# A change to a kernel

A Trainium2 kernel in raw Bass. Each change is traced through the code before it is run; then its result is given, and at the end why.

## The inputs

From the reference program:

~~~python
D_MODEL = 2048
BATCH = 1
SEQ = 512
DEPTH = 2
GRID_W = 64
CTX_LEN = 256
D_MIX = D_MODEL
D_CONV = D_MIX // 4
D_ATTN = D_MIX // 2
D_POOL = D_MIX // 4
N_HEADS = 8
V_DIM = D_ATTN // N_HEADS
QK_DIM = V_DIM // 2
ATTN_SCALE = QK_DIM ** -0.5
Q_BLOCK = 128
CONV_W = 3
POOL_WINDOWS = (2, 4, 8, 16)
N_POOL_GROUPS = 4
POOL_GROUP = D_POOL // N_POOL_GROUPS
ROPE_THETA = 10000.0
LN_EPS = 1e-5
RMS_EPS = 1e-5
DEEPNORM_ALPHA = (2 * DEPTH) ** 0.25
DEEPNORM_BETA = (8 * DEPTH) ** -0.25
SPLIT_SIZES = (D_CONV, D_CONV, D_CONV, D_CONV, D_ATTN, D_ATTN, D_ATTN, D_ATTN, D_POOL, D_POOL)
SPLIT_POINTS = tuple(int(s) for s in np.cumsum(SPLIT_SIZES)[:-1])
D_IN = sum(SPLIT_SIZES)
ATT_K_OFF = 4 * D_CONV + D_ATTN
ATT_V_END = 4 * D_CONV + 3 * D_ATTN
DEPTH_2 = 1
D_MIX_2 = D_MODEL
HEAD_DIM = 64
D_ATTN_2 = D_MIX_2 // 2
D_CONV_2 = D_MIX_2 - D_ATTN_2
N_Q_HEADS = D_ATTN_2 // HEAD_DIM
N_KV_HEADS = 4
GQA_GROUP = N_Q_HEADS // N_KV_HEADS
D_KV = N_KV_HEADS * HEAD_DIM
def setup_inputs(seed=0):
    out = dict(first_inputs(seed))
    for name, value in second_inputs(seed + 1).items():
        if name != "x":
            out[name + "_2"] = value
    return out
def setup_inputs(seed=0):
    import zlib
    import numpy as np
    out = dict(_drawn_inputs(seed))
    spreads = {}
    factors = {'ctx': 4.619,
     'b_mod': 6.473,
     'lam_q1': 8.0,
     'lam_k1': 8.0,
     'lam_q2': 8.0,
     'lam_k2': 8.0,
     'subln_g': 52.34,
     'pool_scale': 58.128,
     'sinks_2': 21.111,
     'rel_bias_2': 3.016}
    for name, (base, spread) in spreads.items():
        noise = np.random.default_rng([zlib.crc32(name.encode()), seed]).standard_normal(out[name].shape)
        drawn = base * np.exp(spread * noise) if base else spread * noise
        out[name] = __import__('jax').numpy.asarray(drawn.astype(out[name].dtype))
    for name, factor in factors.items():
        out[name] = (out[name] * factor).astype(out[name].dtype)
    return out
~~~

## The kernel

This version passes the check below. Parts that the changes do not touch are left out, as marked.

~~~python
import math
from contextlib import ExitStack
import numpy as np
import concourse.bass as bass
from concourse import mybir
F32 = mybir.dt.float32
F32R = mybir.dt.float32r
ALU = mybir.AluOpType
ACT = mybir.ActivationFunctionType
AX_X = mybir.AxisListType.X
P = 128
D = 2048
KT = D // P
SEQ, CTX = 512, 256
# ... lines 15 to 25 left out
MC = 512
MOD_KT = 2
MOD_TILES = KT // MOD_KT
MOD_COLS = MC // P
# ... lines 30 to 46 left out
TILE0 = {}
_at = 0
for _n, _i, _t in STREAM:
    TILE0[_n] = _at
# ... lines 51 to 63 left out
MOD_LAYER = (0, 0, 1, 1, 2)
class At:
# ... lines 66 to 74 left out
    def odd(self):
# ... lines 76 to 86 left out
def build(nc, A, out):
    with ExitStack() as ctx:
# ... lines 89 to 111 left out
        work = sb("work", 4608)
# ... lines 113 to 126 left out
        acc = [psum(f"acc{n}", 512) for n in range(2)]
        S = psum("S", 2048)
        pv = psum("pv", 512)
# ... lines 130 to 137 left out
        POOLW = 2096
# ... lines 139 to 153 left out
        tile_done = sem("tile_done", 2)
# ... lines 155 to 173 left out
        dve_phase = sem("dve_phase")
        conv_done = sem("conv_done", 1)
        box_ready = sem("box_ready")
        box_mm = sem("box_mm")
# ... lines 178 to 224 left out
        pool_done = sem("pool_done", 1)
# ... lines 226 to 228 left out
        def shown(s, n):
            n = (n if isinstance(n, At) else At(n)) + credits[id(s)]
            assert n.c > 0 or n.k, "a wait for nothing"
            return n.val
# ... lines 233 to 248 left out
        def part(c, k, T=SEQ):
# ... lines 250 to 255 left out
        def loop(eng, first, last, body):
            with eng.Fori(first, last) as i:
                body(i)
        PASS = {"c": 0, "a": 1, "b": 2}
        TOK = {"c": CTX, "a": SEQ, "b": SEQ}
        N0 = {"c": 0, "a": 2 * N_HEADS, "b": 2 * N_HEADS + 4 * N_HEADS}
        H_AT = {"c.h": 0, "c.y": 16, "a.h": 32, "a.y": 48, "kv1": 64, "b.h": 80, "b.y": 96, "g.h": 112,
                "pw": 128, "g.y": 136}
        DVE_PHASES = ["setup", "cconv", "chead", "cpool", "cout", "aconv", "ahead", "apool", "aout", "kv1",
                      "bconv", "bhead", "bpool", "bout", "kv2", "attn2", "pw", "out2"]
# ... lines 266 to 271 left out
        def after(phase):
            return DVE_PHASES.index(phase) + 1
        def j_at(phase, i, p=0):
            t = {n: t for n, _, t in STREAM}[phase]
            return At(TILE0[phase] + p, t, i)
        def a_at(phase, i, p=0):
            if phase == "pw":
                return At(TILE0["pw"] + p, 4, i)
            return j_at(phase, i, p) + (4 if phase == "out2" else 0)
        def chunk_at(phase, i, p=0):
# ... lines 282 to 284 left out
        def _(sp):
            def load(j, src):
                sp.wait_ge(lo_done, shown(lo_done, j - 1))
                sp.dma_start(raw[:, j.odd * D:(j.odd + 1) * D], src).then_inc(raw_landed[j.odd], 16)
            def stream(phase, w, t0):
                n_iter, tiles = {n: (i, t) for n, i, t in STREAM}[phase]
                def body(i):
                    for p in range(tiles):
                        load(j_at(phase, i, p), w[bass.ds(i * tiles + (t0 + p), 1)])
# ... lines 294 to 304 left out
            for c in "ca":
                for phase, t0 in (("conv", 0), ("head", 16), ("pool", 48), ("out", 56)):
                    stream(c + phase, w0, t0)
            def kv(i):
                for p, t in ((0, 18), (1, 17)):
                    load(j_at("kv1", i, p), w1[bass.ds(i * 4 + t, 1)])
            loop(sp, 0, N_HEADS, kv)
            for phase, t0 in (("conv", 0), ("head", 16), ("pool", 48), ("out", 56)):
                stream("b" + phase, w1, t0)
            at = 0
            for phase in ("glu", "kv2", "attn2", "pw", "out2"):
# ... lines 316 to 319 left out
        def _(pool):
            def mods(phase, i, tiles=range(MOD_TILES), per=MOD_TILES):
                sets, col = MOD_OF[phase]
                first = (3 * D // MC * MOD_LAYER[sets[0]] + col // MOD_COLS) * MOD_TILES
                for t in tiles:
# ... lines 325 to 327 left out
                    pool.dma_start(mraw[:, m.odd * MOD_KT * MC:(m.odd + 1) * MOD_KT * MC],
                                   A["wm"][bass.ds(i * per + (first + t), 1)]).then_inc(mraw_landed[m.odd], 16)
            def head_step(c):
                def step(i, attn=True):
                    if c + "head" in CHUNK0:
                        mods(c + "head", i, range(MOD_TILES // 2), MOD_TILES // 2)
# ... lines 334 to 341 left out
                    l = PASS[c] - 1
# ... lines 343 to 346 left out
                    if attn:
                        pool.wait_ge(pv_done, shown(pv_done, At(8 * PASS[c], 1, i)))
# ... lines 349 to 352 left out
            def pool_weights(l, phase):
                pool.wait_ge(dve_phase, shown(dve_phase, after(phase)))
                pool.dma_start(work[:, POOLW:POOLW + 512], A["pool_w"][l]).then_inc(pool_w_land, 16)
            def residual(c, phase, x):
                T = TOK.get(c, SEQ)
                def body(i):
                    for p in range(4):
                        if phase in CHUNK0:
                            mods(phase, i, range(2 * p, 2 * p + 2))
                        pool.wait_ge(r_done, shown(r_done, At(R_AT[c] + p - 1, 4, i)))
                        pool.sem_inc(pool_step, 1)
                        pool.dma_start((qb, kb)[p % 2][:, 0:T],
                                       x[:, bass.ds(i * 4 + p, 1), :]).then_inc(xin_land[p % 2], 16)
                loop(pool, 0, 4, body)
            def store(c, dst, count):
                pool.wait_ge(x_ready, shown(x_ready, count))
# ... lines 369 to 376 left out
            def gates0(i):
                first = (2 * D // MC) * MOD_TILES
                for t in range(MOD_TILES):
                    pool.wait_ge(mod_used, shown(mod_used, At(t - 3, MOD_TILES, i)))
                    pool.sem_inc(pool_step, 1)
                    pool.dma_start(gate0[t % 4], A["wm"][bass.ds(i * MOD_TILES + (first + t), 1)])\
                        .then_inc(gate0_landed[t % 4], 16)
            loop(pool, 0, 4, gates0)
            for dst, src in ((edge[:], A["edge"]),
                             (work[:, 0:KT * CTX].rearrange("p (k t) -> p k t", t=CTX), A["ctxT"])):
# ... lines 387 to 394 left out
            pool.wait_ge(dve_phase, shown(dve_phase, after("cpool")))
            pool.dma_start(xy3[:, 0:KT // 2], A["xT"][:, 0:KT // 2]).then_inc(x_land, 16)
            pool.dma_start(work[:, 0:KT // 2 * SEQ].rearrange("p (k t) -> p k t", t=SEQ),
# ... lines 398 to 403 left out
            pool.wait_ge(dve_phase, shown(dve_phase, after("aconv")))
            head_step("a")
            pool_weights(0, "ahead")
            pool.wait_ge(dve_phase, shown(dve_phase, after("apool")))
            pool.wait_ge(x_st, shown(x_st, 16))
            pool.dma_start(work[:, 0:KT * CTX].rearrange("p (k t) -> p k t", t=CTX), c1_d).then_inc(x_land, 16)
            residual("a", "aout", A["xT"])
            def kv1_store(i):
                pool.wait_ge(acc_free, shown(acc_free, a_at("kv1", i, 1) + 1))
# ... lines 413 to 423 left out
            pool.wait_ge(dve_phase, shown(dve_phase, after("bconv")))
            head_step("b")
            pool_weights(1, "bhead")
            pool.wait_ge(dve_phase, shown(dve_phase, after("bpool")))
# ... lines 428 to 430 left out
            pool.wait_ge(dve_phase, shown(dve_phase, after("kv2")))
# ... lines 432 to 439 left out
            pool.wait_ge(dve_phase, shown(dve_phase, after("pw")))
# ... lines 441 to 446 left out
        def _(act):
            def f(out, in_, func=ACT.Copy, **kw):
                return nc.scalar.activation(out, in_, func, **kw)
            def hi(j):
                act.wait_ge(raw_landed[j.odd], shown(raw_landed[j.odd], j.half.times(16) + 16))
                act.wait_ge(tile_done, shown(tile_done, j - 1))
                f(w_hi[:, j.odd * D:(j.odd + 1) * D], raw[:, j.odd * D:(j.odd + 1) * D]).then_inc(hi_done, 1)
            def modulate(c, src, T, scale, bias, first=0, last=KT, normed=None):
                def body(i):
                    for s in range(2):
                        k = i * 2 + s
                        if normed is not None:
                            act.wait_ge(n_ready, shown(n_ready, At(normed + s + 1, 2, i)))
                        if s == 0 or normed is not None:
                            act.wait_ge(hlo_done, shown(hlo_done, At(H_AT[c] + s - 1, 2, i)))
# ... lines 462 to 472 stand in the diff
            def conv(c):
                T, phase = TOK[c], c + "conv"
                def body(g, ctx_norm=None):
                    for p in range(4):
                        j, a = j_at(phase, g, p), a_at(phase, g, p)
                        hi(j + 1)
                        x = acc[a.odd][:, 0:T]
                        if p == 0:
                            act.wait_ge(conv_done, shown(conv_done, At(CONV0[c], 1, g)))
                        act.wait_ge(tile_done, shown(tile_done, j + 1))
                        if p < 3:
                            f(ev[p][:, 0:T], x).then_inc(acc_free, 1)
                        else:
                            half_and_tanh(x, ev[3][:, 0:T], evt[:, 0:T]).then_inc(acc_free, 1)
                        if ctx_norm == 0:
                            squares_to_add("c", CTX, p)
                        if ctx_norm == 1 and p == 1:
                            deviation("c", CTX)
                        if ctx_norm == 1 and p == 3:
                            norm_affine("c", CTX, 0)
# ... lines 493 to 499 left out
            def heads(c):
                T, phase, h0 = TOK[c], c + "head", 8 * PASS[c]
# ... lines 502 to 506 left out
                def step(i, proj=True, attn=True, norm=True):
                    for p in range(4):
                        j, a = j_at(phase, i, p), a_at(phase, i, p)
                        n = At(N0[c] - QT + p, QT, i)
                        hi(j + 1 if proj else j_at(c + "pool", 0, p + 1))
# ... lines 512 to 520 left out
                        if proj:
                            x = acc[a.odd][:, 0:T]
# ... lines 523 to 528 left out
                            act.wait_ge(tile_done, shown(tile_done, j + 1))
# ... lines 530 to 543 left out
                    if attn:
                        act.wait_ge(pv_done, shown(pv_done, At(h0, 1, i)))
                        f(osq[:, 0:T], pv[:, 0:T], ACT.Square).then_inc(osq_done, 1)
# ... lines 547 to 551 left out
                act.wait_ge(dve_phase, shown(dve_phase, after(c + "conv")))
# ... lines 553 to 560 left out
            def pool_tile(c, t):
                phase, T, g = c + "pool", TOK[c], t // 2
                j, a = j_at(phase, 0, t), a_at(phase, 0, t)
                if g >= 2:
                    act.wait_ge(pool_done, shown(pool_done, 4 * PASS[c] + g - 1))
                act.wait_ge(tile_done, shown(tile_done, j + 1))
                u, half, th = ((ev[0], ev[3], evt), (ev[1], ev[2], t1))[g % 2]
                x = acc[a.odd][:, 0:T]
# ... lines 569 to 572 left out
            def pooling(c):
                for t in range(4, 8):
                    hi(j_at(c + "pool", 0, t) + 1)
                    pool_tile(c, t)
            def project_out(c, phase, which):
                T = TOK.get(c, SEQ)
                def body(i, last=False):
                    for p in range(4):
                        j, a = j_at(phase, i, p), a_at(phase, i, p)
                        if not (last and p == 3):
                            hi(j + 1)
                        act.wait_ge(r_done, shown(r_done, At(R_AT[c] + p - 3, 4, i)))
                        act.wait_ge(tile_done, shown(tile_done, j + 1))
                        f(ev[p][:, 0:T], acc[a.odd][:, 0:T], scale=mod(which, 2, i * 4 + p)).then_inc(acc_free, 1)
# ... lines 587 to 598 left out
            def squares(c, T, base, count):
                to = norm_buffers(c)[3]
                N = len(to)
                def body(i):
                    for n in range(N):
                        act.wait_ge(d_ready, shown(d_ready, At(LN_AT[c] + n + 1, N, i)))
                        act.wait_ge(sq_used, shown(sq_used, At(SQ_AT[c] + n + 1 - N, N, i)))
                        f(to[n][:, 0:T], part(c, i * N + (base + n), T), ACT.Square).then_inc(sq_ready, 1)
                loop(act, 0, count // N, body)
# ... lines 608 to 611 left out
            def norm_affine(c, T, layer, first=0, last=KT):
                def body(i):
                    act.wait_ge(n_ready, shown(n_ready, At(LN_AT[c] + 1, 1, i)))
                    f(part(c, i, T), part(c, i, T), ACT.Identity, scale=vec(f"ln_g{layer}", i),
                      bias=vec(f"ln_b{layer}", i)).then_inc(x_ready, 1)
                loop(act, first, last, body)
# ... lines 618 to 630 left out
            act.wait_ge(dve_phase, shown(dve_phase, after("setup")))
# ... lines 632 to 634 left out
            for c, layer, l in (("c", 0, 0), ("a", 0, 0), ("b", 2, 1)):
                T = TOK[c]
                which = {"c": 1, "a": 0, "b": 2}[c]
                if c == "a":
                    act.wait_ge(x_land, shown(x_land, 32))
                    act.wait_ge(tile_done, shown(tile_done, TILE0["aconv"]))
# ... lines 641 to 643 left out
                if c == "b":
                    act.wait_ge(tile_done, shown(tile_done, TILE0["bconv"]))
                    act.drain()
                    modulate("b.h", lambda i: tile(xy, i, SEQ), SEQ, *by_set(2))
# ... lines 648 to 656 stand in the diff
                    act.wait_ge(tile_done, shown(tile_done, TILE0["kv1"]))
                    act.wait_ge(r_done, shown(r_done, 32))
                    modulate("kv1", ctx_tile, CTX, *by_set(3))
                    def kv1(i, squares=False):
                        for p in range(2):
                            j, a = j_at("kv1", i, p), a_at("kv1", i, p)
# ... lines 663 to 670 left out
                            act.wait_ge(tile_done, shown(tile_done, j + 1))
                            f((ev[2], kb)[p][:, 0:CTX], acc[a.odd][:, 0:CTX]).then_inc(acc_free, 1)
# ... lines 673 to 685 left out
            act.wait_ge(tile_done, shown(tile_done, TILE0["glu"]))
            modulate("g.h", lambda i: tile(xy, i, SEQ), SEQ, lambda k: vec("c0", k), lambda k: vec("c1", k),
                     normed=LN_AT["b"])
            def glu(i, first=False):
                for p in range(6):
                    ch, q = p // 3, p % 3
                    j, a = j_at("glu", i, p), a_at("glu", i, p)
                    hi(j + 1)
                    if first and p < 3:
# ... lines 695 to 699 left out
                    act.wait_ge(tile_done, shown(tile_done, j + 1))
                    x = acc[a.odd][:, :]
# ... lines 702 to 707 left out
            glu(0, first=True)
            loop(act, 1, 4, glu)
            for p in range(4):
                j, a = j_at("kv2", 0, p), a_at("kv2", 0, p)
# ... lines 712 to 714 left out
                act.wait_ge(tile_done, shown(tile_done, j + 1))
                f((k2[:, 0:512], k2[:, 512:1024], ev[3][:], ev[1][:])[p], acc[a.odd][:, :]).then_inc(acc_free, 1)
# ... lines 717 to 731 left out
            def attn2(i, proj=True, attn=True, silu=False):
                for p in range(2):
                    j, a = j_at("attn2", i, p), a_at("attn2", i, p)
# ... lines 735 to 752 left out
                    if proj:
                        if p == 1:
                            act.wait_ge(gate_used, shown(gate_used, At(24, 1, i)))
                        act.wait_ge(tile_done, shown(tile_done, j + 1))
                        if p == 0:
                            f(qb[:], acc[a.odd][:, :], scale=QK ** -0.5).then_inc(acc_free, 1)
                            if not attn:
                                deviation("cln", SEQ)
                        else:
                            half_and_tanh(acc[a.odd][:, :], ev[3][:], evt[:]).then_inc(acc_free, 1)
            attn2(0, attn=False)
            loop(act, 1, 5, lambda i: attn2(i, silu=True))
# ... lines 765 to 771 stand in the diff
                    hi(j + 1)
                    for s in range(2):
                        m = 2 * t + s
                        a = a_at("pw", i, m)
                        act.wait_ge(dve_phase, shown(dve_phase, after("attn2")))
# ... lines 777 to 779 left out
                        else:
                            act.wait_ge(tile_done, shown(tile_done, j + 1))
                        f(ev[s][:], acc[a.odd][:, :], ACT.Identity,
                          bias=vec("b_pw", i * 4 + m)).then_inc(acc_free, 1)
            loop(act, 0, 2, pw)
            act.wait_ge(dve_phase, shown(dve_phase, after("pw")))
            act.wait_ge(tile_done, shown(tile_done, TILE0["out2"]))
            split_y("g", SEQ)
            project_out("g", "out2", 4)
            squares("g", SEQ, 0, KT)
            deviation("g", SEQ)
            norm_affine("g", SEQ, 2)
# ... lines 792 to 799 stand in the diff
                    T = o.shape[1]
                    x = slice(k * SEQ, k * SEQ + T)
                    mm(o, w_hi[:, w], h_hi[:, x], start=n == 0, stop=False)
# ... lines 803 to 812 stand in the diff
                pe.wait_ge(mod_out, shown(mod_out, q))
                for v in range(len(MOD_OF[phase][0])):
                    for s in range(MOD_COLS):
                        n = MOD_COLS * v + s
                        last = mm(mod_ps[:, n:n + 1], macc[:, MC * v + P * s:MC * v + P * (s + 1)], ones[:, 0:1],
                                  start=True, stop=True)
                last.then_inc(mod_red, 1)
            def conv(c):
                phase = c + "conv"
                def body(g, ctx_norm=None):
                    for p in range(4):
                        weight_tile(j_at(phase, g, p), a_at(phase, g, p), TOK[c], H_AT[c + ".h"], p == 0)
                        if phase in CHUNK0 and p == 3:
                            reduce_mod(phase, g)
                        if ctx_norm == 1 and p == 0:
                            added_squares_sum("c", CTX)
# ... lines 829 to 834 left out
            def heads(c):
                T, phase, h0 = TOK[c], c + "head", 8 * PASS[c]
# ... lines 837 to 840 left out
                def scores(i, qt):
# ... lines 842 to 847 left out
                    for m in (1, 0):
# ... lines 849 to 852 left out
                        last = mm(S[:, 1024 * m:1024 * m + T], q, kb[h, 0:T], start=True, stop=True)
                        if ctx_keys:
                            last = mm(S[:, 1024 * m + T:1024 * m + NK], q, kb[h, T:NK], start=True, stop=True)
# ... lines 856 to 861 left out
                def step(i, proj=True, attn=True, norm=True, chunk=0, half=0):
                    for p in range(4):
                        if proj:
                            weight_tile(j_at(phase, i, p), a_at(phase, i, p), T, H_AT[c + ".h"])
# ... lines 866 to 870 left out
                        else:
                            weight_tile(j_at(c + "pool", 0, p), a_at(c + "pool", 0, p), T, H_AT[c + ".h"])
# ... lines 873 to 876 left out
                    if attn:
# ... lines 878 to 882 left out
                        for k in range(NK // P):
                            last = mm(pv[:, 0:T], vtok[:, P * k:P * (k + 1)], a_t[:, k * T:(k + 1) * T],
                                      start=k == 0, stop=k == NK // P - 1)
                        last.then_inc(pv_done, 1)
                    if proj:
                        pe.wait_ge(acc_free, shown(acc_free, a_at(phase, i, 2) + 1))
# ... lines 889 to 897 left out
                    if attn:
# ... lines 899 to 903 left out
                        mm(misc[:, 0:T], ones[:], osq[:, 0:T], start=True, stop=True).then_inc(ms_done, 1)
                def two_steps(i):
                    step(i * 2, chunk=i)
                    step(i * 2 + 1, chunk=i, half=1)
                step(0, attn=False, norm=False)
# ... lines 909 to 938 stand in the diff
            def square_sums(c, T, count):
                squares = norm_buffers(c)[3]
                for k in range(count):
                    pe.wait_ge(sq_ready, shown(sq_ready, LN_AT[c] + k + 1))
                    mm(misc[:, 0:T], ones[:], squares[k % len(squares)][:, 0:T], start=k == 0, stop=k == count - 1)\
                        .then_inc(sq_used, 1)
            def added_squares_sum(c, T):
                pe.wait_ge(sqsum_ready, shown(sqsum_ready, LN_NO[c] + 1))
                mm(pv[:, 0:T], ones[:], norm_buffers(c)[1][:, 0:T], start=True, stop=True).then_inc(sq_used, 1)
            grant(pe, m0_used, m0_cols, tile_done, s_ready, t_done, pv_done, vt_done, sq_used, pv2_done)
            pe.wait_ge(setup_dve, shown(setup_dve, 1))
            def mod0_chunk(i, s):
                pe.wait_ge(m0_row, shown(m0_row, At(s - 1, 2, i)))
                for slot in range(4):
                    pe.wait_ge(m0_landed[slot], shown(m0_landed[slot], At(s, 2, i).times(16) + 16))
                    for n in range(D // MC):
                        k = slot * (D // MC) + n
                        last = mm(S[0:2, MC * s:MC * (s + 1)], csil[:, k:k + 17:16],
                                  xy[:, slot * D + n * MC:slot * D + (n + 1) * MC], start=k == 0, stop=k == KT - 1)
                    last.then_inc(m0_used, 1)
            def mod0_columns(i, s):
                pe.wait_ge(m0_row, shown(m0_row, At(s + 1, 2, i)))
                for h in range(MOD_COLS):
                    at = 2 * MOD_COLS * s + 2 * h
                    last = mm(pv[:, bass.ds(i * (4 * MOD_COLS) + at, 2)], ev[s][0:2, P * h:P * (h + 1)], ident[0:2, 0:2],
                              start=True, stop=True)
                last.then_inc(m0_cols, 1)
            def mod0(i, first=False):
                mod0_chunk(i, 0)
                if first:
                    pe.wait_ge(consts, shown(consts, 6 * 16))
                    mm(acc[0][0:16, 0:384], ev[3][0:32, 0:16], ev[3][0:32, 16:400], start=True, stop=True)\
# ... lines 971 to 976 left out
            mod0(0, first=True)
            loop(pe, 1, MOD0_CHUNKS // 2, mod0)
            mod0_columns(MOD0_CHUNKS // 2 - 1, 1)
            for c in "cab":
# ... lines 981 to 984 left out
                mean(c, TOK[c])
                if c == "a":
                    def kv1(i):
                        for p in range(2):
                            weight_tile(j_at("kv1", i, p), a_at("kv1", i, p), CTX, H_AT["kv1"], p == 0)
                        pe.wait_ge(acc_free, shown(acc_free, a_at("kv1", i, 0) + 1))
# ... lines 991 to 997 left out
                if c == "b":
                    square_sums(c, TOK[c], KT)
            h2 = H_AT["g.h"]
            def glu(i):
                for p in range(6):
                    weight_tile(j_at("glu", i, p), a_at("glu", i, p), SEQ, h2, p == 0)
            loop(pe, 0, 4, glu)
            for p in range(4):
                weight_tile(j_at("kv2", 0, p), a_at("kv2", 0, p), SEQ, h2)
                if p == 2:
                    mean("cln", SEQ)
            for v in range(2):
                pe.wait_ge(acc_free, shown(acc_free, a_at("kv2", 0, 2 + v) + 1))
# ... lines 1011 to 1016 left out
            def attn2(pair, proj=True, attn=True):
                def step(i):
                    if attn:
                        pe.wait_ge(acc_free, shown(acc_free, a_at("attn2", i, -2) + 1))
                        for e in range(2):
                            pe.wait_ge(t2_evac, shown(t2_evac, At(e - 3, 2, i)))
                            h = slice(QK * e, QK * (e + 1))
                            for b in range(4):
                                k0 = 512 * pair + P * max(b - 1, 0)
                                n = 256 if b else P
                                last = mm(S[:, 1024 * e + 256 * (b + 1) - n:1024 * e + 256 * (b + 1)],
                                          qb[h, P * b:P * (b + 1)], k2[h, k0:k0 + n], start=True, stop=True)
                            last.then_inc(s2_ready, 1)
                    if proj:
                        weight_tile(j_at("attn2", i, 0), a_at("attn2", i, 0), SEQ, h2)
# ... lines 1032 to 1038 left out
                    if proj:
                        weight_tile(j_at("attn2", i, 1), a_at("attn2", i, 1), SEQ, h2)
                    if attn:
                        pe.wait_ge(t2_evac, shown(t2_evac, At(0, 2, i)))
                        pe.wait_ge(y2_done, shown(y2_done, At(-1, 1, i)))
                        for e in range(2):
                            for b in range(4):
                                for x in range(2 if b else 1):
                                    v = 256 * (b - x) + QK * (2 * pair + e)
                                    p = 256 * b + (P if x == 0 else 0)
                                    last = mm(pv[QK * e:QK * (e + 1), P * b:P * (b + 1)], vtok[:, v:v + QK],
# ... lines 1050 to 1056 left out
            def pw(i):
                for t in range(2):
                    j = j_at("pw", i, t)
                    pe.wait_ge(lo_done, shown(lo_done, j + 1))
                    for s in range(2):
                        a = a_at("pw", i, 2 * t + s)
                        pe.wait_ge(acc_free, shown(acc_free, a - 1))
                        product(acc[a.odd][:, :], j, range(8), 8 * s, H_AT["pw"]).then_inc((pw_done, tile_done)[s], 1)
            loop(pe, 0, 2, pw)
# ... lines 1066 to 1069 left out
        def _(dve):
            tt, ts, stt = nc.vector.tensor_tensor, nc.vector.tensor_scalar, nc.vector.scalar_tensor_tensor
            phases_done = [0]
            def phase_done(name):
                dve.drain()
                dve.sem_inc(dve_phase, 1)
                assert DVE_PHASES[phases_done[0]] == name, name
                phases_done[0] += 1
            def lo(j):
                dve.wait_ge(hi_done, shown(hi_done, j + 1))
                s = slice(j.odd * D, (j.odd + 1) * D)
                tt(w_lo[:, s], raw[:, s], w_hi[:, s].bitcast(F32), ALU.subtract).then_inc(lo_done, 1)
            def modulated(c, T, i):
                for s in range(2):
                    dve.wait_ge(hhi_done, shown(hhi_done, At(H_AT[c] + s + 1, 2, i)))
                    tt(tile(h_lo, i * 2 + s, T), whole[s][:, 0:T], tile(h_hi, i * 2 + s, T).bitcast(F32),
                       ALU.subtract).then_inc(hlo_done, 1)
            def modulate(c, src, T, scale, bias, first=0, last=KT):
                def body(i):
                    dve.drain()
                    k = i * 2 + 1
                    ts(whole[1][:, 0:T], src(k), scale(k), bias(k), ALU.mult, ALU.add)
# ... lines 1092 to 1105 stand in the diff
                    m = chunk_at(phase, i).times(MOD_TILES) + t
                    for kk in range(MOD_KT):
                        k = MOD_KT * t + kk
                        if k:
                            dve.drain()
                        if kk == 0 and phase == "mod0":
                            dve.wait_ge(gate0_landed[t % 4], shown(gate0_landed[t % 4], At(t // 4, 2, i).times(16) + 16))
                        elif kk == 0:
                            landed = (m - 4 * MOD_TILES).half.times(16) + 16
                            dve.wait_ge(mraw_landed[m.odd], shown(mraw_landed[m.odd], landed))
                        for v, w in enumerate(sets):
                            s = macc[:, MC * v:MC * (v + 1)]
                            slot = gate0[t % 4] if phase == "mod0" else gate0[m.odd]
# ... lines 1119 to 1139 left out
            def conv(c, l):
                T, phase = TOK[c], c + "conv"
                v = work[:, 0:T + 2]
                y, g = t1[:, 0:T], t2[:, 0:T]
                nc.vector.memset(work[:, 0:1], 0.0)
                nc.vector.memset(work[:, T + 1:T + 2], 0.0)
                dve.drain()
                def body(i, ctx_norm=None):
                    for p in range(4):
                        j, a = j_at(phase, i, p), a_at(phase, i, p)
                        lo(j + 1)
                        if ctx_norm == 0:
                            centre("c", CTX, p)
                            if p:
                                add_squares("c", CTX, p - 1)
                        if ctx_norm == 1 and p == 0:
                            add_squares("c", CTX, 3)
                            dve.drain()
                            dve.sem_inc(sqsum_ready, 1)
                        if ctx_norm == 1 and p == 1:
                            variance("c", CTX, KT)
                        if ctx_norm == 1 and p == 3:
                            normalise("c", CTX, 0, KT)
                        if phase in CHUNK0:
                            mod_tiles(phase, i, ((0, 1, 2), (3, 4, 5), (6, 7), ())[p])
                        if p == 2:
                            dve.wait_ge(acc_free, shown(acc_free, a_at(phase, i, 1) + 1))
                            tt(work[:, 1:T + 1], ev[0][:, 0:T], ev[1][:, 0:T], ALU.mult)
                            dve.drain()
                            ts(y, v[:, 0:T], vec(f"conv_w{l}", i), None, ALU.mult)
                            for tap in (1, 2):
                                dve.drain()
                                stt(y, v[:, tap:tap + T], vec(f"conv_w{l}", i + 4 * tap), y, ALU.mult, ALU.add)
                    dve.drain()
                    dve.wait_ge(acc_free, shown(acc_free, a_at(phase, i, 3) + 1))
                    tt(y, y, ev[2][:, 0:T], ALU.mult)
                    stt(g, evt[:, 0:T], 1.0, ev[3][:, 0:T], ALU.add, ALU.mult)
                    dve.drain()
                    tt(part(c, i, T), y, g, ALU.mult).then_inc(conv_done, 1)
                    if phase in CHUNK0:
                        mod_columns(phase, i)
# ... lines 1181 to 1187 left out
            def heads(c, l):
                T, phase, h0 = TOK[c], c + "head", 8 * PASS[c]
# ... lines 1190 to 1194 left out
                def head_norm(i):
# ... lines 1196 to 1198 left out
                    tt(t2[:, 0:T], pv[:, 0:T], t2[:, 0:T], ALU.mult)
# ... lines 1200 to 1205 left out
                def step(i, proj=True, attn=True, norm=True, chunk=0, half=0):
                    for p in range(4):
# ... lines 1208 to 1214 left out
                        lo(j_at(phase, i, p) + 1 if proj else j_at(c + "pool", 0, p + 1))
# ... lines 1216 to 1229 left out
                        if proj and p == 3:
                            dve.drain()
                            dve.wait_ge(acc_free, shown(acc_free, a_at(phase, i, 1) + 1))
# ... lines 1233 to 1239 left out
                            else:
                                for x, o in ((ev[0], qb), (ev[1], kb)):
                                    if x is ev[1]:
# ... lines 1243 to 1252 left out
                    if proj:
                        dve.wait_ge(acc_free, shown(acc_free, a_at(phase, i, 3) + 1))
# ... lines 1255 to 1276 left out
            def pooling(c, l):
                T, phase = TOK[c], c + "pool"
                L = T + 2 * PAD
                box = [work[:, 528 * n:528 * n + L] for n in range(3)]
                d = work[:, 1584:1584 + T]
# ... lines 1282 to 1289 stand in the diff
                    u = box[0][:, PAD:PAD + T]
                    nc.vector.tensor_copy(u, u_in[:, 0:T])
                    src, n, dst = 0, 1, 1
                    while n < w:
                        dve.drain()
# ... lines 1295 to 1301 left out
                    for at, e in ((0, 0), (T - 8, 8)):
                        tt(cut[:, e:e + 8], s[:, o + at:o + at + 8], edge[:, 16 * g + e:16 * g + e + 8], ALU.mult)
                    dve.drain()
                    for at, e in ((0, 0), (T - 8, 8)):
# ... lines 1306 to 1314 stand in the diff
                phase_done(phase)
            def project_out(c, phase, alpha):
                T = TOK.get(c, SEQ)
                nc.vector.memset(t1[:, 0:T], 0.0)
                dve.drain()
                def body(i, last=False):
                    for p in range(4):
                        if not (last and p == 3):
                            lo(j_at(phase, i, p) + 1)
                        if phase in CHUNK0:
                            mod_tiles(phase, i, (2 * p, 2 * p + 1))
                        dve.wait_ge(acc_free, shown(acc_free, a_at(phase, i, p) + 1))
                        dve.wait_ge(xin_land[p % 2], shown(xin_land[p % 2], At(R_AT[c] // 2 + p // 2, 2, i).times(16) + 16))
                        r = part(c, i * 4 + p, T)
                        stt(r, (qb, kb)[p % 2][:, 0:T], alpha, ev[p][:, 0:T], ALU.mult, ALU.add)
                        dve.drain()
                        tt(t1[:, 0:T], t1[:, 0:T], r, ALU.add).then_inc(r_done, 1)
                    if phase in CHUNK0:
                        mod_columns(phase, i)
# ... lines 1334 to 1341 left out
            def less_mean(c, T, count):
                mean = norm_buffers(c)[0]
                dve.wait_ge(mean_done, shown(mean_done, LN_NO[c] + 1))
                ts(mean[:, 0:T], pv[:, 0:T], 1.0 / (count * P), None, ALU.mult)
                dve.drain()
            def centred(c, T, base, count):
                less_mean(c, T, count)
                def centre(i):
                    for n in range(4):
                        x = tile(xy, i * 4 + (base + n), T)
                        tt(x, x, t2[:, 0:T], ALU.subtract).then_inc(d_ready, 1)
                loop(dve, 0, count // 4, centre)
# ... lines 1354 to 1363 left out
            def variance(c, T, count):
                _, var, bank, _ = norm_buffers(c)
                dve.wait_ge(sq_used, shown(sq_used, SQ_AT[c] + (1 if c in "ca" else count)))
                ts(var[:, 0:T], bank[:, 0:T], 1.0 / (count * P), EPS, ALU.mult, ALU.add).then_inc(ln_var, 1)
            def normalise(c, T, base, count, first=True):
                var = norm_buffers(c)[1]
                if first:
# ... lines 1371 to 1373 left out
                def scale(i):
                    for n in range(min(count, 4)):
                        x = part(c, i * 4 + (base + n), T)
                        tt(x, x, var[:, 0:T], ALU.mult).then_inc(n_ready, 1)
                if count <= 4:
                    scale(0)
                else:
                    loop(dve, 0, count // 4, scale)
            nc.vector.memset(ones[:], 1.0)
            grant(dve, lo_done, hlo_done, sq_added, mod_used, mod_out, conv_done, qk_ready, gate_used, var_ready, y_done, r_done, b_used,
                  u2_ready, ypw_done, pool_done, y2_done, gs_done)
# ... lines 1385 to 1413 left out
            tt(evt[0:16, 0:384], evt[0:16, 0:384], acc[0][0:16, 0:384], ALU.add).then_inc(setup_dve, 1)
            loop(dve, 1, 4, mod0)
            lo(At(0))
            dve.wait_ge(m0_cols, shown(m0_cols, MOD0_CHUNKS))
            for w in range(2):
                tt(modc[:, 48 * w:48 * w + 32], pv[:, 0:64].rearrange("p (m v) -> p m v", v=2)[:, :, w],
# ... lines 1420 to 1424 left out
            for c, l in (("c", 0), ("a", 0), ("b", 1)):
                T = TOK[c]
# ... lines 1427 to 1431 left out
                    nc.vector.memset(norm_buffers("c")[1], 0.0)
                if c == "b":
                    dve.wait_ge(x_ready, shown(x_ready, 32))
                    modulate("b.h", lambda i: tile(xy, i, SEQ), SEQ, *by_set(2))
                    dve.wait_ge(x_st, shown(x_st, 32))
# ... lines 1437 to 1443 stand in the diff
                    modulate("kv1", ctx_tile, CTX, *by_set(3))
                    less_mean("a", SEQ, KT)
                    nc.vector.memset(norm_buffers("a")[1][:], 0.0)
                    def kv1(i):
                        for p in range(2):
                            lo(j_at("kv1", i, p) + 1)
                    def kv1_norm(i):
                        lo(j_at("kv1", i, 0) + 1)
                        centre("a", SEQ, i)
                        add_squares("a", SEQ, i - 1)
                        lo(j_at("kv1", i, 1) + 1)
# ... lines 1455 to 1457 left out
                    lo(j_at("kv1", 4, 0) + 1)
# ... lines 1459 to 1461 left out
                    lo(j_at("kv1", 4, 1) + 1)
# ... lines 1463 to 1467 left out
                    normalise("a", SEQ, KT // 2, KT // 2, first=False)
# ... lines 1469 to 1481 left out
            nc.vector.memset(work[:, 0:TAPS - 1], 0.0)
# ... lines 1483 to 1485 left out
            def taps(c, part):
                u = tile(xy, c + 8, SEQ)
                for tap in TAP_PARTS[part]:
                    if tap == 0:
                        ts(u, work[:, 0:SEQ], vec("dw", c * TAPS), vec("dw_b", c), ALU.mult, ALU.add)
                    else:
                        dve.drain()
                        stt(u, work[:, tap:tap + SEQ], vec("dw", c * TAPS + tap), u, ALU.mult, ALU.add)
# ... lines 1494 to 1497 left out
            def glu(i, first=False):
                for ch in range(2):
                    for q in range(3):
                        lo(j_at("glu", i, 3 * ch + q) + 1)
                        if first and ch and q == 0:
                            dve.wait_ge(x_st, shown(x_st, 48))
                        if ch or not first:
                            taps(i * 2 + (ch - 1), q)
                    dve.wait_ge(acc_free, shown(acc_free, a_at("glu", i, 3 * ch + 1) + 1))
                    stt(work[:, TAPS - 1:TAPS - 1 + SEQ], evt[:], 1.0, ev[0][:], ALU.add, ALU.mult).then_inc(conv_done, 1)
                    dve.drain()
                    dve.wait_ge(acc_free, shown(acc_free, a_at("glu", i, 3 * ch + 2) + 1))
                    stt(gates[:, bass.ds(i * 1024 + 512 * ch, SEQ)], ev[3][:], 1.0, ev[2][:],
                        ALU.add, ALU.mult).then_inc(gs_done, 1)
            glu(0, first=True)
            loop(dve, 1, 4, glu)
            for p in range(4):
                lo(j_at("kv2", 0, p) + 1)
# ... lines 1516 to 1528 left out
            def attn2(i, proj=True, attn=True, silu=False):
                B = ev[1][:, :].rearrange("p (e k) -> p e k", e=2)
                for p in range(2):
                    if proj:
                        lo(j_at("attn2", i, p) + 1)
# ... lines 1534 to 1566 left out
                if proj:
                    dve.wait_ge(acc_free, shown(acc_free, a_at("attn2", i, 1) + 1))
# ... lines 1569 to 1571 left out
                if attn:
                    dve.wait_ge(pv2_done, shown(pv2_done, At(0, 1, i)))
                    y = tile(xy, i - 1, SEQ)
                    tt(y, pv[:, :], y, ALU.mult).then_inc(y2_done, 1)
            attn2(0, attn=False)
            loop(dve, 1, 5, lambda i: attn2(i, silu=True))
# ... lines 1578 to 1584 stand in the diff
                    for s in range(2):
                        m = 2 * t + s
                        dve.wait_ge(acc_free, shown(acc_free, a_at("pw", i, m) + 1))
                        tt(tile(xy, i * 4 + (8 + m), SEQ), ev[s][:], gates[:, bass.ds(i * 2048 + 512 * m, SEQ)],
                           ALU.mult).then_inc(ypw_done, 1)
            loop(dve, 0, 2, pw)
            phase_done("pw")
            split_y("g.y", SEQ)
# ... lines 1593 to 1607 left out
def edge_table():
    T = 64
    out = np.zeros((4, 16), np.float32)
    for g, w in enumerate(WINDOWS):
        for e in range(16):
            t = e if e < 8 else T - 16 + e
            lo, hi = max(t - w // 2, 0), min(t + w - w // 2, T)
            out[g, e] = np.float32(1) / np.float32(hi - lo)
# ... lines 1616 to 1627 left out
def kernel(x, c, ctx, c_ctx, w_mod, b_mod, w_in, conv_w, lam_q1, lam_k1, lam_q2, lam_k2, subln_g,
# ... lines 1629 to 1654 left out
    pw = tiles(np.asarray(w_pw_2)[0]).reshape(4, 2, P, D // 2).transpose(0, 2, 1, 3).reshape(4, P, D)
# ... lines 1656 to 1671 left out
    arrays = {
        "w0": np.concatenate([by_group(tiles(w_in[0])), tiles(w_out[0])]),
        "w1": np.concatenate([by_group(tiles(w_in[1])), tiles(w_out[1])]),
        "w2": np.concatenate([weave(ga, gb, gc), tiles(k2), tiles(v2), weave(q2, g2), pw, tiles(wo2)]),
# ... lines 1676 to 1693 left out
~~~

## The check

Each version is built for the chip and then run in the instruction-level simulator with its race detector on. The run must end, and the outputs must be finite and agree with the reference within bounds. A version can fail by a data race, a semaphore race, a deadlock, NaN or inf, wrong values, a read of memory that it has not written, or a refusal by the build. The simulator fills memory that was never written with NaN and refuses most reads of bytes that still belong to an earlier tile.

## Change 1, to the kernel above

~~~diff
--- before.py
+++ after.py
@@ -462,11 +462,11 @@
                             f(whole[s][:, 0:T], src(k), ACT.Identity, scale=scale(k), bias=bias(k))
                         f(tile(h_hi, k, T), src(k), ACT.Identity, scale=scale(k), bias=bias(k)).then_inc(hhi_done, 1)
                 loop(act, first // 2, last // 2, body)
-            def split_y(c, T, count=KT, base=0):
+            def split_y(c, T, first=0, last=KT, base=0):
                 def body(i):
                     for s in range(4):
                         f(tile(h_hi, i * 4 + s, T), part(c, i * 4 + (base + s), T)).then_inc(hhi_done, 1)
-                loop(act, 0, count // 4, body)
+                loop(act, first // 4, last // 4, body)
             def half_and_tanh(x, half, th):
                 f(half, x, ACT.Copy, scale=0.5)
                 return f(th, x, ACT.Tanh, scale=0.5)
@@ -648,9 +648,12 @@
                 conv(c)
                 heads(c)
                 pooling(c)
+                act.wait_ge(dve_phase, shown(dve_phase, after(c + "head")))
+                act.wait_ge(tile_done, shown(tile_done, TILE0[c + "out"]))
+                if c != "c":
+                    split_y(c, T, 0, 12)
                 act.wait_ge(dve_phase, shown(dve_phase, after(c + "pool")))
-                act.wait_ge(tile_done, shown(tile_done, TILE0[c + "out"]))
-                split_y(c, T)
+                split_y(c, T, 0 if c == "c" else 12)
                 project_out(c, c + "out", which)
                 if c == "a":
                     act.wait_ge(x_land, shown(x_land, 48))
@@ -765,7 +768,7 @@
             loop(act, 5, 8, attn2)
             attn2(8, proj=False)
             act.wait_ge(tile_done, shown(tile_done, TILE0["pw"]))
-            split_y("g", SEQ, 8, 8)
+            split_y("g", SEQ, 0, 8, base=8)
             def pw(i):
                 for t in range(2):
                     j = j_at("pw", i, t)
@@ -792,8 +795,10 @@
         @block.tensor
         def _(pe):
             mm = nc.tensor.matmul
-            def product(o, j, ks, w_k0=0, split_before=None):
+            def product(o, j, ks, w_k0=0, split_before=None, beside=None):
                 for n, k in enumerate(ks):
+                    if beside is not None and n == 3:
+                        beside()
                     if split_before is not None:
                         pe.wait_ge(hlo_done, shown(hlo_done, split_before + k + 1))
                     w = slice(j.odd * D + (w_k0 + n) * P, j.odd * D + (w_k0 + n + 1) * P)
@@ -803,10 +808,11 @@
                     mm(o, w_hi[:, w], h_lo[:, x], start=False, stop=False)
                     last = mm(o, w_lo[:, w], h_hi[:, x], start=False, stop=n == len(ks) - 1)
                 return last
-            def weight_tile(j, a, T, h, first=False):
+            def weight_tile(j, a, T, h, first=False, beside=None):
                 pe.wait_ge(lo_done, shown(lo_done, j + 1))
                 pe.wait_ge(acc_free, shown(acc_free, a - 1))
-                product(acc[a.odd][:, 0:T], j, range(KT), split_before=h if first else None).then_inc(tile_done, 1)
+                product(acc[a.odd][:, 0:T], j, range(KT), split_before=h if first else None,
+                        beside=beside).then_inc(tile_done, 1)
             def reduce_mod(phase, i):
                 q = chunk_at(phase, i)
                 pe.wait_ge(macc_ready, shown(macc_ready, q + 1))
@@ -909,30 +915,38 @@
                 step(1, norm=False, half=1)
                 loop(pe, 1, N_HEADS // 2, two_steps)
                 step(N_HEADS, proj=False)
+            def mix(c, g):
+                T = TOK[c]
+                pe.wait_ge(box_ready, shown(box_ready, 4 * PASS[c] + g + 1))
+                pe.wait_ge(pool_done, shown(pool_done, 4 * PASS[c] + g))
+                mm(pv[:, 0:T], work[:, POOLW + P * g:POOLW + P * (g + 1)], work[:, 1584:1584 + T],
+                   start=True, stop=True).then_inc(box_mm, 1)
             def pooling(c):
                 T, phase = TOK[c], c + "pool"
-                def mix(g):
-                    pe.wait_ge(box_ready, shown(box_ready, 4 * PASS[c] + g + 1))
-                    pe.wait_ge(pool_done, shown(pool_done, 4 * PASS[c] + g))
-                    mm(pv[:, 0:T], work[:, POOLW + P * g:POOLW + P * (g + 1)], work[:, 1584:1584 + T],
-                       start=True, stop=True).then_inc(box_mm, 1)
                 for t in range(4, 8):
-                    weight_tile(j_at(phase, 0, t), a_at(phase, 0, t), T, H_AT[c + ".h"])
+                    weight_tile(j_at(phase, 0, t), a_at(phase, 0, t), T, H_AT[c + ".h"],
+                                beside=(lambda: mix(c, t - 5)) if t >= 6 and T == SEQ else None)
+                    if t >= 6 and T < SEQ:
+                        mix(c, t - 5)
+                if T < SEQ:
+                    mix(c, 3)
                     if t == 4:
                         pe.wait_ge(pool_w_land, shown(pool_w_land, 16 * (PASS[c] + 1)))
                         pe.wait_ge(y_done, shown(y_done, 8 * (PASS[c] + 1)))
-                    if t % 2 == 0:
-                        mix(t // 2 - 2)
-                for g in (2, 3):
-                    mix(g)
+                        mix(c, 0)
             def project_out(c, phase):
                 T = TOK.get(c, SEQ)
-                def body(i):
+                def body(i, beside=None):
                     for p in range(4):
-                        weight_tile(j_at(phase, i, p), a_at(phase, i, p), T, H_AT[c + ".y"], p == 0)
+                        weight_tile(j_at(phase, i, p), a_at(phase, i, p), T, H_AT[c + ".y"], p == 0,
+                                    beside=beside if p == 0 else None)
                         if phase in CHUNK0 and p == 3:
                             reduce_mod(phase, i)
-                loop(pe, 0, 4, body)
+                if c in "ab":
+                    body(0, beside=lambda: mix(c, 3))
+                    loop(pe, 1, 4, body)
+                else:
+                    loop(pe, 0, 4, body)
             def mean(c, T):
                 pe.wait_ge(rsum_ready, shown(rsum_ready, LN_NO[c] + 1))
                 mm(pv[:, 0:T], ones[:], t1[:, 0:T], start=True, stop=True).then_inc(mean_done, 1)
@@ -1092,14 +1106,14 @@
                     dve.drain()
                     modulated(c, T, i)
                 loop(dve, first // 2, last // 2, body)
-            def split_y(c, T, count=KT, base=0):
+            def split_y(c, T, first=0, last=KT, base=0):
                 def body(i):
                     for s in range(4):
                         k = i * 4 + s
                         dve.wait_ge(hhi_done, shown(hhi_done, At(H_AT[c] + s + 1, 4, i)))
                         tt(tile(h_lo, k, T), part(c[0], i * 4 + (base + s), T), tile(h_hi, k, T).bitcast(F32),
                            ALU.subtract).then_inc(hlo_done, 1)
-                loop(dve, 0, count // 4, body)
+                loop(dve, first // 4, last // 4, body)
             def mod_tiles(phase, i, tiles):
                 sets, _ = MOD_OF[phase]
                 for t in tiles:
@@ -1282,8 +1296,9 @@
                 nc.vector.memset(box[0][:, 0:PAD], 0.0)
                 nc.vector.memset(box[0][:, PAD + T:L], 0.0)
                 for g, w in enumerate(WINDOWS):
-                    for t in ((5,), (6, 7), (8,), ())[g]:
-                        lo(j_at(phase, 0, t))
+                    if T < SEQ:
+                        for t in ((5,), (6, 7), (8,), ())[g]:
+                            lo(j_at(phase, 0, t))
                     u_in, half, th = ((ev[0], ev[3], evt), (ev[1], ev[2], t1))[g % 2]
                     cut = small[:, 8:24]
                     dve.wait_ge(acc_free, shown(acc_free, a_at(phase, g, 0) + 1))
@@ -1306,9 +1321,13 @@
                         last = tt(d[:, at:at + 8], cut[:, e:e + 8], u[:, at:at + 8], ALU.subtract)
                     dve.drain()
                     dve.sem_inc(box_ready, 1)
+                    if T == SEQ:
+                        lo(j_at(phase, 0, g + 5))
                     dve.wait_ge(acc_free, shown(acc_free, a_at(phase, g, 1) + 1))
                     stt(t2[:, 0:T], th[:, 0:T], 1.0, half[:, 0:T], ALU.add, ALU.mult)
                     dve.drain()
+                    if g == 3 and T == SEQ:
+                        split_y(c + ".y", T, 0, 12)
                     dve.wait_ge(box_mm, shown(box_mm, 4 * PASS[c] + g + 1))
                     stt(part(c, 12 + g, T), pv[:, 0:T], vec(f"pool_s{l}", g), t2[:, 0:T],
                         ALU.mult, ALU.mult).then_inc(pool_done, 1)
@@ -1437,7 +1456,7 @@
                 conv(c, l)
                 heads(c, l)
                 pooling(c, l)
-                split_y(c + ".y", T)
+                split_y(c + ".y", T, 12 if T == SEQ else 0)
                 project_out(c, c + "out", ALPHA1)
                 if c == "a":
                     dve.wait_ge(x_land, shown(x_land, 48))
@@ -1578,7 +1597,7 @@
             loop(dve, 5, 8, attn2)
             attn2(8, proj=False)
             phase_done("attn2")
-            split_y("pw", SEQ, 8, 8)
+            split_y("pw", SEQ, 0, 8, base=8)
             def pw(i):
                 for t in range(2):
                     lo(j_at("pw", i, t) + 1)
~~~

### Trace

1. The hunks, in order.
 - ACT `split_y`: signature changes from `count, base` to `first, last, base`; touches `h_hi`, `hhi_done`.
 - ACT main loop: for passes a and b, tiles 0 to 11 are split before the pool phase and 12 to 15 after it; pass c does all 16 after it. Touches `dve_phase`, `tile_done`.
 - ACT `split_y("g", SEQ, 0, 8, base=8)`: the call is adapted.
 - PE `product` and `weight_tile`: a `beside` callback runs at n == 3, between matmuls on `acc[a.odd]`.
 - PE `mix` is hoisted; `pooling` and `project_out` are rewritten. Touches `pv`, `work`, `box_ready`, `pool_done`, `box_mm`, `pool_w_land`, `y_done`.
 - DVE `split_y`: the same signature change; `h_lo`, `hlo_done`.
 - DVE `pooling`: the `lo` schedule is split by T, and a `split_y` of 0 to 12 is added at g == 3.
 - DVE main loop and the "pw" call: adapted.

2. ACT and DVE `split_y` ranges. For T == SEQ, ACT runs `loop(act, 0, 3)` and then `loop(act, 3, 4)`; DVE does the same, first trips 0 to 2 and then trip 3. For pass c both run 0 to 4. For "pw", `first=0, last=8, base=8` gives trips 0 and 1, with source tiles 8 to 15 and destinations 0 to 7, equal to the former `count=8, base=8`. `split_y("g", SEQ)` and `split_y("g.y", SEQ)` use the defaults 0 and 16. Does any remaining call pass `count` positionally? Every printed call has been adapted. The counts of `hhi_done` and `hlo_done` stay at 16 per use.

3. PE `pooling`, read by indentation. The loop `for t in range(4, 8):` stands at 16 spaces. Its body at 20 spaces now holds `weight_tile(...)` and `if t >= 6 and T < SEQ: mix(c, t - 5)`. Then `if T < SEQ:` stands at 16 spaces, so it ends the loop. Inside it, at 20 spaces, come `mix(c, 3)` and the unchanged context line `if t == 4:`, which guards `pe.wait_ge(pool_w_land, ...)`, `pe.wait_ge(y_done, ...)` and the new `mix(c, 0)`. After the loop t is 7. Question: does `mix(c, 0)` ever get issued? The test `t == 4` is evaluated once, with t = 7, and is false. For T == SEQ the whole block is skipped. So no pass issues `mix(c, 0)`, and the waits on `pool_w_land` and `y_done` are gone too.

4. Are there other callers of `mix` with g = 0? The `beside` lambda in `pooling` gives t - 5 = 1 and 2 at t = 6 and 7. `project_out` gives `mix(c, 3)`. None gives 0. The lambda's late-bound `t` is harmless, since it is called inside the same trip.

5. Who else raises `box_mm`? Its one printed increment is `.then_inc(box_mm, 1)` in `mix`. It is declared `sem("box_mm")` without the second argument that `pool_done` has (`sem("pool_done", 1)`), and the printed `grant` lists do not name it. So it starts with nothing to meet a wait for 1.

6. Run the first pass, c = "c", with PASS 0, T = 256. DVE, g = 0:
 - `lo(j_at(phase, 0, 5))` waits `hi_done` for tile 5. ACT `pooling` issues `hi(j_at(c + "pool", 0, 4) + 1)`, which is tile 5, before its first `pool_tile`, so this can pass.
 - `acc_free` waits for tiles 0 and 1, whose matmuls PE issues in the last head step (`weight_tile(j_at(c + "pool", 0, p), ...)`, p from 0 to 3).
 - `dve.sem_inc(box_ready, 1)` makes it 1.
 - `dve.wait_ge(box_mm, shown(box_mm, 4 * PASS[c] + g + 1))` waits for 1.
 Only a `mix` on PE can release this wait.

7. PE in the same pass:
 - t = 4: `lo_done` for tile 4 comes from the last head step, `lo(j_at(c + "pool", 0, p + 1))` at p = 3. `acc_free` at a - 1 needs evacuations through tile 2. It can run.
 - t = 5: `lo` of tile 5 was done at g = 0; `acc_free` needs evacuations through tile 3. It can run.
 - t = 6: `pe.wait_ge(lo_done, shown(lo_done, j + 1))` needs `lo` of tile 6. With T < SEQ, DVE does that under `((5,), (6, 7), (8,), ())[g]` at g = 1, which lies behind the `box_mm` wait of g = 0. PE stops here.
 Even without that wait the following `mix(c, 1)` would need `box_ready` at 2 and `pool_done` at 1 above its credit, both behind the same DVE wait.

8. ACT in the same pass: `pool_tile(c, 4)` has g = 2 and executes `act.wait_ge(pool_done, shown(pool_done, 4 * PASS[c] + g - 1))`, one pooled group. The first `pool_done` from a group follows the `box_mm` wait on DVE. So ACT cannot evacuate tile 4 and cannot reach `hi` of tile 6. That is a second path to the same stall: PE's tile 6 also needs `acc_free` for tile 4.

9. Can a wait be met out of turn, so that the circle opens? DVE waits for `box_mm` from PE; PE's next increment lies after tile 6, which needs DVE's `lo`. ACT waits for DVE's `pool_done`. SP's `load` waits on `lo_done`, and Pool waits on `dve_phase` after "cpool", which `phase_done` gives only after the four groups. The Trainium skill describes the engines as separate instruction streams that meet only through semaphores, and DVE's queue as one in order; so nothing later on DVE's stream can overtake its stopped wait. The circle is closed on every schedule.

10. Does something fail before this point? The first pass is c, and its conv and head code is unchanged. The hoisted `mix` needs `TOK`, `work`, `pv` and `POOLW`, all in scope. The `beside` default of None leaves other products alone. In `project_out`, `body(0, ...)` takes a plain integer where a loop register stood, as `step(0, ...)` and `glu(0, first=True)` do elsewhere, and `0 * 4 + p` style indices remain valid. The assertion in `shown` sees `pool_done` counts above zero with the credit. The matmul in `mix` writes 256 or 512 fp32 columns of `pv`, one 2 KiB bank, within the bank rule in the Trainium skill's PSUM page. No build refusal shows.

11. Races that the missing `pool_w_land` wait would allow: `mix(c, 1)` would read `work[:, POOLW + 128:...]` without a wait for the DMA that fills it. That read is never reached, because PE stops at tile 6 in pass c. The early ACT split of tiles 0 to 11 runs for passes a and b only, also never reached.

12. Weighing: the certain fault, met first, is the dead `if t == 4:` after the loop, which removes `mix(c, 0)`. DVE is left on `box_mm`, PE on `lo_done`, ACT on `pool_done`, in the first pooling phase. The unordered weight read is later and hidden behind it. The forecast is that the run never ends: a deadlock.

Verdict before the run: it deadlocks (chance of passing: 2 in 100).

### Result

The version deadlocked.

~~~text
DeadlockException: Deadlock detected!
simulate(): machine quiescent with 9 timeline(s) still parked — deadlock:
  Core 0: DVE waits for PE, PE waits for DVE.
  The program has branches, so an instruction said to be still to come may never run.
  Core 0: DVE is stuck at I-14479 (TensorScalarPtr, kernel.py:1332): box_mm (Sem138) is 0 and must be >= 1. PE I-6630 (Matmult, kernel.py:922) would add 1, but comes 50 instructions after I-6579, where PE is stuck; 8 more instructions would add to it.
  Core 0: PE is stuck at I-6579 (EventSemaphore, just before kernel.py:807): lo_done (Sem110) is 56 and must be >= 57. DVE I-14481 (TensorTensor, kernel.py:1095) would add 1, but comes 1 instruction after I-14479, where DVE is stuck; 121 more instructions would add to it.
  Core 0: ACT is stuck at I-2143 (EventSemaphore, just before kernel.py:449): pool_done (Sem187) is 1 and must be >= 2. DVE I-14479 (TensorScalarPtr, kernel.py:1332) would add 1, but DVE is stuck at it; 11 more instructions would add to it.
  Core 0: PL is stuck at I-956 (DMACopy, kernel.py:396): dve_phase (Sem135) is 3 and must be >= 4. DVE I-14552 (Drain, just after kernel.py:1332) would add 1, but comes 58 instructions after I-14479, where DVE is stuck; 14 more instructions would add to it.
  Core 0: SP is stuck at I-19226 (FusedRegOps, just before kernel.py:288): lo_done (Sem1
~~~

## Trying a fix

Step 3 found it: `mix(c, 0)` sits behind a dead `if t == 4:`. Steps 6 to 8 match: DVE has `box_mm` 0, needs 1; PE `lo_done` 56, needs 57; ACT `pool_done` 1, needs 2. SP's line is cut. Both waits and the mix must return to the loop.

~~~diff
--- before.py
+++ after.py
@@ -927,12 +927,12 @@
                     weight_tile(j_at(phase, 0, t), a_at(phase, 0, t), T, H_AT[c + ".h"],
                                 beside=(lambda: mix(c, t - 5)) if t >= 6 and T == SEQ else None)
+                    if t == 4:
+                        pe.wait_ge(pool_w_land, shown(pool_w_land, 16 * (PASS[c] + 1)))
+                        pe.wait_ge(y_done, shown(y_done, 8 * (PASS[c] + 1)))
+                        mix(c, 0)
                     if t >= 6 and T < SEQ:
                         mix(c, t - 5)
                 if T < SEQ:
                     mix(c, 3)
-                    if t == 4:
-                        pe.wait_ge(pool_w_land, shown(pool_w_land, 16 * (PASS[c] + 1)))
-                        pe.wait_ge(y_done, shown(y_done, 8 * (PASS[c] + 1)))
-                        mix(c, 0)
             def project_out(c, phase):
                 T = TOK.get(c, SEQ)
~~~

`mix(c, 0)` now follows tile 4 in every pass, so `box_mm` reaches 1 and DVE goes on to the `lo` of tile 6. Each pass issues groups 0 to 3 once. In passes a and b, group 3 runs inside the first output tile, whose first three `hlo_done` counts come from the early split, before DVE waits for it. The remaining risk is an ordering in those two passes or in left-out lines that the deadlock hid. Chance of passing: 88 in 100.

The patched version passed the check.

The run confirms that group 0's `mix` in the loop cures the deadlock. It also shows that the ordering risk named in the forecast, in passes a and b and in left-out lines, did not come about in the simulator; the patched version was not run on a chip. The patch gives up nothing of the change and adds no order beyond the kernel's former waits. No printed place needs the same mend.

## Why change 1 failed

The rule, from the code, is that each `box_mm` wait of DVE needs its own `mix`, issued before PE needs anything that DVE does behind that wait. Before the change `if t == 4:` and `if t % 2 == 0:` both stood in the loop body, so group 0's `mix` followed tile 4. A chip would hang too: the Trainium skill's page on debugging hangs names an unsatisfiable set of semaphore waits as a usual cause.

The trace in hindsight. The forecast was right: the run deadlocked in the first pooling phase. Steps 3 and 6 to 9 decided it and hold.

Two side remarks are false, and neither bears on the verdict. Step 1 says that ACT splits tiles 0 to 11 before the pool phase. ACT splits them after its own `pooling(c)` and after the wait on `tile_done` for `TILE0[c + "out"]`, ahead only of the wait for DVE's pool phase to end. Step 2 says that `hhi_done` and `hlo_done` stay at 16 per use; the "pw" use has 8, as two trips of four and the `H_AT` entries 128 and 136 show.

The result settles step 5: `box_mm` held 0, so it had no credit. It also settles step 10's question about an earlier failure.

Step 11's second fault, the read of pool weights without a wait for their DMA, was never reached. The patched version does not have it, since in each pass the `pool_w_land` wait again precedes every `mix`.

To carry over. When a call is moved around a loop's end, check at which indentation each guard on the loop variable now runs, and count that every group's semaphore wait still has its own increment issued before the waiting engines need one another.
